# A change to a kernel

A Trainium2 kernel in Tile. Each change is traced through the code before it is run; then its result is given, and at the end why.

## The inputs

From the reference program:

~~~python
D_MODEL = 1024
BATCH = 1
SEQ = 2048
DEPTH = 1
GRID_W = 64
CTX_LEN = 256
HG_DIM = 128
HG_WIDTH = D_MODEL // 2
HG_HEADS = HG_WIDTH // HG_DIM
MLP_WIDTH = D_MODEL - HG_WIDTH
MLP_HEADS = 4
MLP_DIM = MLP_WIDTH // MLP_HEADS
MLP_CHUNK = 128
SCAN_CHUNK = 32
MIX_WIDTH = HG_WIDTH + MLP_WIDTH
PROJ_WIDTH = 5 * HG_WIDTH + 2 * MLP_WIDTH
D_FF = 2816
CONV_W = 3
EPS = 1e-6
kernel_name = "hybrid_hgrn2_gmlp_dit_prefix"
_drawn_inputs = setup_inputs
def setup_inputs(seed: int = 0) -> dict:
    key = jax.random.key(seed)
    ks = jax.random.split(key, 22)
    nrm = jax.random.normal
    L, D, F = DEPTH, D_MODEL, D_FF
    return {
        "x": nrm(ks[0], (BATCH, SEQ, D), jnp.float32),
        "c": nrm(ks[1], (BATCH, D), jnp.float32),
        "ctx": nrm(ks[2], (BATCH, CTX_LEN, D), jnp.float32),
        "c_ctx": nrm(ks[3], (D,), jnp.float32),
        "w_ada": nrm(ks[4], (L, D, 6 * D), jnp.float32) * (0.5 * D ** -0.5),
        "b_ada": nrm(ks[5], (L, 6 * D), jnp.float32) * 0.02,
        "norm_mix": 1.0 + 0.1 * nrm(ks[6], (L, D), jnp.float32),
        "norm_ffn": 1.0 + 0.1 * nrm(ks[7], (L, D), jnp.float32),
        "w_in": nrm(ks[8], (L, D, PROJ_WIDTH), jnp.float32) * D ** -0.5,
        "lb_logits_fwd": nrm(ks[9], (L, HG_WIDTH), jnp.float32),
        "lb_logits_bwd": nrm(ks[10], (L, HG_WIDTH), jnp.float32),
        "hg_norm": 1.0 + 0.1 * nrm(ks[11], (L, HG_WIDTH), jnp.float32),
        "sgu_norm_g": 1.0 + 0.1 * nrm(ks[12], (L, MLP_WIDTH), jnp.float32),
        "sgu_norm_b": 0.02 * nrm(ks[13], (L, MLP_WIDTH), jnp.float32),
        "w_spatial": nrm(ks[14], (L, MLP_HEADS, MLP_CHUNK, MLP_CHUNK), jnp.float32) * MLP_CHUNK ** -0.5,
        "b_spatial": 1.0 + 0.1 * nrm(ks[15], (L, MLP_HEADS, MLP_CHUNK), jnp.float32),
        "w_out": nrm(ks[16], (L, MIX_WIDTH, D), jnp.float32) * MIX_WIDTH ** -0.5,
        "w_up": nrm(ks[17], (L, D, 2 * F), jnp.float32) * D ** -0.5,
        "conv_w": nrm(ks[18], (L, CONV_W, CONV_W, F), jnp.float32) / CONV_W,
        "conv_b": 0.02 * nrm(ks[19], (L, F), jnp.float32),
        "w_down": nrm(ks[20], (L, F, D), jnp.float32) * F ** -0.5,
        "norm_final": 1.0 + 0.1 * nrm(ks[21], (D,), jnp.float32),
    }
def setup_inputs(seed=0):
    import zlib
    import numpy as np
    out = dict(_drawn_inputs(seed))
    spreads = {}
    factors = {'ctx': 200.0,
     'c_ctx': 123.725,
     'hg_norm': 3.737,
     'sgu_norm_g': 3.804,
     'sgu_norm_b': 25.181,
     'b_spatial': 3.641,
     'conv_b': 8.0}
    for name, (base, spread) in spreads.items():
        noise = np.random.default_rng([zlib.crc32(name.encode()), seed]).standard_normal(out[name].shape)
        drawn = base * np.exp(spread * noise) if base else spread * noise
        out[name] = __import__('jax').numpy.asarray(drawn.astype(out[name].dtype))
    for name, factor in factors.items():
        out[name] = (out[name] * factor).astype(out[name].dtype)
    return out
~~~

## The kernel

This version passes the check below. Parts that the changes do not touch are left out, as marked.

~~~python
from contextlib import ExitStack, nullcontext
import numpy as np
import concourse.bass as bass
from concourse import mybir
from concourse.masks import make_identity
from concourse._compat import with_exitstack
F32 = mybir.dt.float32
F32R = mybir.dt.float32r
BF16 = mybir.dt.bfloat16
U8 = mybir.dt.uint8
AF = mybir.ActivationFunctionType
ALU = mybir.AluOpType
# ... lines 13 to 18 stand in the diff
TH = SEQ // 2
NCH = TH // P
CTX = 256
HW = 512
NH = 4
FF = 2816
NF = FF // P
GW = 64
RH = TH // GW
EPS = 1e-6
LV = [1, 2, 4, 8, 16, 32, 64]
AL = 512
LATE = (5, 6, 7)
LAST = (4, 6, 5, 7)
def level_masks():
    i = np.arange(P)
    m = []
    for b in LV:
        same = (i[:, None] // (2 * b)) == (i[None, :] // (2 * b))
        opp = (i[:, None] // b) != (i[None, :] // b)
        m.append(same & opp)
    m.append(np.eye(P, dtype=bool))
    return np.ascontiguousarray(np.stack(m, 1).reshape(P, 8 * P).astype(np.float32))
def view(t, off, dims):
    return bass.AP(t.tensor, t.offset + off, [list(t.ap[0])] + [list(d) for d in dims])
class Tensor:
    def __init__(self, engine):
        self.engine, self.t = engine, 0.0
    def matmul(self, out, lhsT, rhs, **kw):
# ... lines 48 to 54 stand in the diff
        return self.engine.transpose(out, in_, identity)
class Kept:
    def __init__(self, engine, pin):
        self.engine, self.pin = engine, pin
    def __getattr__(self, name):
        f = getattr(self.engine, name)
        return lambda *a, **kw: self.pin(f(*a, **kw))
@with_exitstack
def tile_trunk(ctx, tc, x, c, cx, c_ctx, w_ada, b_ada, norm_mix, norm_ffn, w_in, hg_norm, sgu_g, sgu_b,
               w_sp, b_sp, w_out, w_up, conv_w, conv_b, w_down, norm_final, masks, out):
    nc = tc.nc
    V, S, G, T = nc.vector, nc.scalar, nc.gpsimd, Tensor(nc.tensor)
    ld = nc.sync.dma_start
    st = nc.sync.dma_start
    pin = tc.keep_in_program_order
    x = x[0]
    w_ada, w_in, w_out, w_up, w_down = w_ada[0], w_in[0], w_out[0], w_up[0], w_down[0]
    cst = ctx.enter_context(tc.tile_pool(name="cst", bufs=1))
    dr = ctx.enter_context(tc.tile_pool(name="dr", bufs=1, space=DRAM))
    ident = cst.tile([P, P], F32, name="ident")
    make_identity(nc, ident)
    ones_r = cst.tile([P, P], F32R, name="ones_r")
    nc.gpsimd.tensor_scalar(out=ones_r, in0=ident, scalar1=0.0, scalar2=1.0, op0=ALU.mult, op1=ALU.add)
    ones = ones_r.bitcast(F32)
    vec = cst.tile([P, 50], F32, name="vec")
    taps = cst.tile([P, 9 * NF], F32, name="taps")
    mhalf = cst.tile([P, 8], F32, name="mhalf")
    G.memset(mhalf, -0.5)
    nmix, nffn, hgn, sgg, sgb, cvb = (vec[:, 0:8], vec[:, 8:16], vec[:, 16:20], vec[:, 20:24], vec[:, 24:28], vec[:, 28:50])
    a1 = cst.tile([P, 2, 8], F32, name="a1")
    s1 = cst.tile([P, 2, 8], F32, name="s1")
    a2 = cst.tile([P, 8], F32, name="a2")
    s2 = cst.tile([P, 8], F32, name="s2")
    cs2 = cst.tile([P, 8, 2], F32, name="cs2")
    g_d = dr.tile([2, D], F32, name="g_d")
    oT_d = [dr.tile([P, NK, TH], F32, name=f"oT{hh}") for hh in range(2)]
    xh_d = dr.tile([P, NK, TH], F32, name="xh_d")
    xl_d = dr.tile([P, NK, TH], F32, name="xl_d")
    wo_d = dr.tile([P, NK, 2, D], F32, name="wo_d")
    wd_d = [dr.tile([P, 2, D], F32, name=f"wd{j}") for j in range(NF // 2)]
    xn_d = [dr.tile([P, D], F32, name=f"xn{i}") for i in range(2 * NCH)]
    def rstd(pool, ss, n, scale, bias=EPS, keep=lambda i: i, out=None):
# ... lines 97 to 101 left out
    def split(hi, lo, raw, eng=None, keep=lambda i: i):
        keep(S.copy(hi, raw))
        (eng or G).tensor_sub(lo, raw, hi.bitcast(F32))
    def mm3(ps, lhi, llo, rhi, rlo, first, last):
        T.matmul(ps, lhi, rhi, start=first, stop=False)
        T.matmul(ps, lhi, rlo, start=False, stop=False)
        T.matmul(ps, llo, rhi, start=False, stop=last)
    class Pump:
        def __init__(self):
            self.tasks, self.soon, self.at = [], [], 0.0
        def add(self, g):
            self.tasks.append(g)
        def later(self, fn, wait):
            self.soon.append((T.t + wait, fn))
        def step(self):
            while self.tasks:
                try:
                    wait = next(self.tasks[0])
                except StopIteration:
                    self.tasks.pop(0)
                    continue
                self.at = T.t + wait
                return
        def slot(self):
            due = [fn for at, fn in self.soon if at <= T.t]
            self.soon = [e for e in self.soon if e[0] > T.t]
            for fn in due:
                fn()
            if self.tasks and T.t >= self.at:
                self.step()
        def drain(self):
            while self.tasks:
                self.step()
        def flush(self):
            while self.soon:
                todo, self.soon = self.soon, []
                for _, fn in todo:
                    fn()
    hg_q, bg_q = Pump(), Pump()
    def slot():
        hg_q.slot()
        bg_q.slot()
    es1, esh, esk, esw = ExitStack(), ExitStack(), ExitStack(), ExitStack()
    with es1:
        ps = es1.enter_context(tc.tile_pool(name="ps1", bufs=1, space=PSUM, reuse_waits="tile"))
        p1 = es1.enter_context(tc.tile_pool(name="p1", bufs=1, reuse_waits="tile"))
        pm = es1.enter_context(tc.tile_pool(name="pm", bufs=1, reuse_waits="tile"))
        pk = esk.enter_context(tc.tile_pool(name="pk", bufs=1, side="right", reuse_waits="tile"))
        ph = esh.enter_context(tc.tile_pool(name="ph", bufs=1, side="right", reuse_waits="tile"))
# ... lines 151 to 157 stand in the diff
        def bank(tag):
            return ps.tile([P, 512], F32, tag=tag, name=tag, bufs={"pj": 3, "sc": 2, "mi": 3}[tag])
        def keep_busy(n):
            t = bank("pj")
            for i in range(n):
                T.matmul(t[:, :P], ident, ident, start=True, stop=True)
        def raw_tile():
            return p1.tile([P, D], F32, tag="raw", name="raw", bufs=3)
        w_raw, w_free = {}, [0, 1]
        def load_raw(key):
            raw = raw_tile().rearrange("p (k c) -> p k c", c=P)
            ld(raw, w_in[:, key[0]:key[0] + P].rearrange("(k p) c -> p k c", p=P))
            w_raw[key] = raw
        def split_w(key, eng=V):
            if key not in w_raw:
                load_raw(key)
            raw, at = w_raw.pop(key), w_free.pop(0)
            hi = p1.tile([P, NK, P], F32R, tag=f"whi{at}", name="whi", align_bytes=AL)
            lo = p1.tile([P, NK, P], F32R, tag=f"wlo{at}", name="wlo", align_bytes=AL)
            split(hi, lo, raw, eng)
            return hi, lo, at
        def x_sums():
            return pm.tile([P, 8], F32, tag="xss", name="xss", bufs=2)
        def x_square(xs, ss, i0=0, keep=pin):
            for i, xt in enumerate(xs):
                jk = pm.tile([P, D], BF16, tag="acc", name="xjk")
                keep(S.activation(jk, xt, AF.Square, accum_out=ss[:, i0 + i:i0 + i + 1]))
        def x_scale(xs, ss, keep=pin):
            r = rstd(pm, ss[:, :len(xs)], len(xs), 1.0 / D, keep=keep)
            for i, xt in enumerate(xs):
                keep(V.tensor_scalar(out=xt, in0=xt, scalar1=r[:, i:i + 1], scalar2=None, op0=ALU.mult))
        def x_mod(pt, which, k, hi, lo, n, eng):
            fl = pm.tile([P, 512], F32, tag="sig", name="xfl", bufs=2)
            V.tensor_scalar(out=fl[:, :n], in0=pt, scalar1=a1[:, which, k:k + 1], scalar2=s1[:, which, k:k + 1],
                            op0=ALU.mult, op1=ALU.add)
            S.activation(hi, pt, AF.Identity, bias=s1[:, which, k:k + 1], scale=a1[:, which, k:k + 1])
            eng.tensor_sub(lo, fl[:, :n], hi.bitcast(F32))
        def rows_of(src, t0, n):
            return [src[(t0 + i) * P:(t0 + i + 1) * P, :] for i in range(n)]
        cc = pm.tile([P, 2, 8], F32, name="cc")
        ld(cc[:, 0, :], c[0].rearrange("(p k) -> p k", k=8))
        ld(cc[:, 1, :], c_ctx.rearrange("(p k) -> p k", k=8))
        sg = pm.tile([P, 2, 8], F32, name="sg")
        wv = w_ada.rearrange("(p k) e -> p k e", k=8)
        wts, rows, pa, nxt = {}, {}, {}, {}
        pct = [bank("mi"), bank("mi"), bank("mi"), bank("sc")]
        xc = [raw_tile() for i in range(2)]
        acc = ph.tile([P, 2, 512], F32, tag="qs", name="acc")
# ... lines 206 to 211 left out
        bc = pm.tile([P, 16], F32, name="bc")
        def ada_products(g, k0, k1):
            if k0 == 0:
                pa[g] = bank("pj")
            for k in range(k0, k1):
                T.matmul(pa[g][:2, :], cs2[:, k, :], wts[g, k // 4][:, k % 4, :], start=(k == 0), stop=(k == 7))
        def ada_rows(g, tag):
            rows[g] = pm.tile([2, 512], F32, tag=tag, name="rows", bufs=2)
            S.copy(rows[g], pa.pop(g)[:2, :])
# ... lines 221 to 229 left out
        def ada_ones(w, to, o):
            for j in range(4):
                T.matmul(to[:, o + 2 * j:o + 2 * j + 2], acc[:, w, j * P:(j + 1) * P], ones[:, :2], start=True, stop=True)
            put_ada(1, to[:, o:o + 8].rearrange("p (j u) -> p u j", u=2)[:, :1, :], w, w + 1)
        def put_ada(g, cols, w0, w1):
            sl = slice(4 * (g % 2), 4 * (g % 2) + 4)
            dst = (s1, a1)[g // 2][:, w0:w1, sl]
            V.tensor_add(dst, cols, view(bc, 4 * g, [[0, w1 - w0], [1, 4]]))
            if g > 1:
                V.tensor_mul(dst, dst, view(vec, sl.start, [[0, w1 - w0], [1, 4]]))
        chl = pk.tile([P, NK, CTX], F32R, tag="F", name="ch", align_bytes=AL)
        cll = ph.tile([P, NK, CTX], F32R, tag="Q", name="cl", align_bytes=AL)
        def ctx_mod(k):
            pt = pct[k // 2][:, (k % 2) * 256:(k % 2) * 256 + 256]
            sc, sh = a1[:, 1, k:k + 1], s1[:, 1, k:k + 1]
            fl = pm.tile([P, 512], F32, tag="sig", name="xfl", bufs=2)
            if k < 4 or k == LAST[1]:
                S.activation(fl[:, :CTX], pt, AF.Identity, bias=sh, scale=sc)
                S.copy(chl[:, k, :], fl[:, :CTX])
            else:
                S.activation(chl[:, k, :], pt, AF.Identity, bias=sh, scale=sc)
                V.tensor_scalar(out=fl[:, :CTX], in0=pt, scalar1=sc, scalar2=sh, op0=ALU.mult, op1=ALU.add)
            V.tensor_sub(cll[:, k, :], fl[:, :CTX], chl[:, k, :].bitcast(F32))
        opened = {}
        def ctx_products(c, ks):
            hi, lo, _ = nxt[c, CTX]
            pj = opened[c, CTX]
            for k in ks:
                mm3(pj[:, :CTX], hi[:, k, :], lo[:, k, :], chl[:, k, :], cll[:, k, :], k == 0, False)
        xg = [ph.tile([P, D], F32, tag=t, name="xg", bufs=2) for t in ("vt", "vt", "sgt", "sgt")]
        x_rows = [x[i * P:(i + 1) * P, :] for i in range(2 * NCH)]
        with tc.manual_schedule():
# ... lines 262 to 264 left out
            vr = pm.tile([66, P], F32, tag="gu", name="vr", bufs=2)
# ... lines 266 to 279 left out
            small = bank("sc")
# ... lines 281 to 315 left out
            for c in (0, HW):
                opened[c, CTX] = bank("pj")
# ... lines 318 to 324 left out
        def x_first(g0, xs):
            for k in range(NK):
                pt = bank("mi")
                for i in range(4):
                    pin(T.transpose(pt[:, i * P:(i + 1) * P], xs[i][:, k * P:(k + 1) * P], ident))
                sl = slice(g0 * P, g0 * P + 512)
                x_mod(pt, 0, k, xh[:, k, sl], xl[:, k, sl], 512, V)
# ... lines 332 to 334 left out
        def x_start():
            xk = [pk.tile([P, 2, D], F32, tag="K", name="xk", bufs=2, align_bytes=AL) for i in range(2)]
# ... lines 337 to 340 left out
                for i in range(2 * q, 2 * q + 2):
                    pin(ld(xs[i], x_rows[4 + i]))
                if q:
                    x_scale(xg, ss)
                yield 2.0 + 3.0 * q
            for i, w in enumerate(x_first(0, xg)):
                if i in (1, 2):
                    x_square(xs[2 * i - 2:2 * i], ss2, 2 * i - 2)
                if i == 3:
                    x_scale(xs, ss2)
                yield w
            done.add("x0a")
            yield 3.0
            yield from x_first(4, xs)
        def x_second():
            xk = pk.tile([P, 2, D], F32, tag="K", name="xk2", bufs=2, align_bytes=AL)
            sp = pk.tile([P, 4, 512], F32R, tag="K", name="sp", bufs=2, align_bytes=AL)
            xs = [xk[:, 0, :], xk[:, 1, :]]
            n = 0
            for g in range(0, NCH, 2):
                for i in range(2):
                    ld(xs[i], x_rows[NCH + g + i])
                yield 6.0
                ss = x_sums()
                x_square(xs, ss)
                x_scale(xs, ss)
                yield 6.0
                for k in range(0, NK, 2):
                    pt = bank("mi")
                    for kk in range(2):
                        for i in range(2):
                            o = kk * 256 + i * P
                            pin(T.transpose(pt[:, o:o + P], xk[:, i, (k + kk) * P:(k + kk + 1) * P], ident))
                    b = 2 * (n % 2)
                    n += 1
                    for kk in range(2):
                        sl = slice(kk * 256, kk * 256 + 256)
                        x_mod(pt[:, sl], 0, k + kk, sp[:, b, sl], sp[:, b + 1, sl], 256, V if kk else G)
                    for t, d in ((0, xh_d), (1, xl_d)):
                        st(d[:, k:k + 2, g * P:g * P + 256], sp[:, b + t, :].bitcast(F32).rearrange("p (k c) -> p k c", k=2))
                    yield 2.2
        def misc():
# ... lines 383 to 389 stand in the diff
            bsb = pm.tile([P, NH, P], F32, tag="nt", name="bsb", bufs=2)
            ld(bsb, b_sp[0:1].broadcast_to([P, NH, P]))
            yield 5.0
            pv = bank("mi")
            for h in range(NH):
                T.transpose(pv[:, h * P:(h + 1) * P], wsr[:, h, :], ident)
            V.tensor_copy(wsT, pv.rearrange("p (h q) -> p h q", q=P))
            yield 2.5
            pv = bank("mi")
            for h in range(NH):
                T.matmul(pv[:, h * P:(h + 1) * P], ones, wsT[:, h, :], start=True, stop=True)
            for h in range(NH):
                V.scalar_tensor_tensor(out=rh[:, h, :], in0=pv[:, h * P:(h + 1) * P], scalar=sgb[:, h:h + 1],
                                       in1=bsb[:, h, :], op0=ALU.mult, op1=ALU.add)
            yield 0.0
        def conv_taps():
            cw = conv_w[0].rearrange("a b (f p) -> (a b f) p", p=P)
            for i in range(2):
                tr = pm.tile([99, P], F32, tag="nt", name="tr", bufs=2)
                ld(tr, cw[i * 99:(i + 1) * 99, :])
                yield 5.0
                pv = bank("mi")
                T.transpose(pv[:, :99], tr, ident[:99, :99])
                V.tensor_copy(taps[:, i * 99:(i + 1) * 99], pv[:, :99])
        def level_update(arr, W, B, tot, kk):
            n = W // (2 * B)
            nb = W // B
            o = view(arr, 0, [[2 * B, n], [W + B, 2], [1, B]])
            if kk:
                t = view(tot, nb + 1, [[2, n], [-(nb + 1), 2], [0, B]])
            else:
                t = view(tot, 1, [[2, n], [nb - 1, 2], [0, B]])
            if B < 4 and not kk:
                o = view(arr, 0, [[W + B, 2], [2 * B, n], [1, B]])
                t = view(tot, 1, [[nb - 1, 2], [2, n], [0, B]])
            V.tensor_mul(o, o, t)
        def next_tot(tot, W, B):
            nb = W // B
            od = B in (1, 4, 16, 64)
            t2 = ph.tile([P, 2 * (W // (2 if od else 4))], F32, tag=f"T{int(od)}", name="tot")
            t2 = t2[:, :nb].rearrange("p (d n) -> p d n", d=2)
            pin(V.tensor_mul(t2, tot[:, :, 0::2], tot[:, :, 1::2]))
            return t2
        def run_banks(banks, peek=None):
            keys = [(b[0], b[2]) for b in banks]
            tail = [(peek, 512)] if peek is not None else []
            for i, (col, n0, n, sink, pre) in enumerate(banks):
# ... lines 437 to 444 left out
                hi, lo, at = nxt[keys[i]]
# ... lines 446 to 448 left out
                pj = pj or bank("pj")
                sl = slice(n0, n0 + n)
                for k in ks:
                    if k and n == 512:
                        slot()
                    T.matmul(pj[:, :n], hi[:, k, :], hiT[:, k, sl], start=(k == 0), stop=False)
                    T.matmul(pj[:, :n], hi[:, k, :], loT[:, k, sl], start=False, stop=False)
                    T.matmul(pj[:, :n], lo[:, k, :], hiT[:, k, sl], start=False, stop=(k == NK - 1))
# ... lines 457 to 462 left out
        def sink_gate(F, K, d_t, d_k):
            def f(n0, n, pj):
                S.activation(F[:, d_t, n0:n0 + n], pj, AF.Sigmoid)
                S.activation(K[:, d_k, n0:n0 + n], pj, AF.Sigmoid, scale=-1.0)
            return f
        def sink_gate_x(F, K, d_t, d_k):
            def f(n0, n, pj):
                S.activation(F[:, d_t, n0:n0 + n], pj, AF.Sigmoid)
                if d_k == 0:
                    o = view(K, n0, [[TH + 1, 2], [2, n // 2]])
                else:
                    o = view(K, n0 + TH, [[1 - TH, 2], [2, n // 2]])
                S.activation(o, pj.rearrange("p (m h) -> p h m", h=2), AF.Sigmoid, scale=-1.0)
            return f
        def level_keys(K, B, tot, K2=None):
            W, nb = TH, TH // B
            K2 = K2 if K2 is not None else pk.tile([P, 2, W], F32, tag="K", name="K2", bufs=2, align_bytes=AL)
            if B == P // 2:
                n = W // (2 * B)
                src = [[2 * B, n], [B, 2], [1, B]]
                t = view(tot, nb + 1, [[2, n], [-(nb + 1), 2], [0, B]])
                V.tensor_mul(view(K2, 0, [[2 * B, n], [W + B, 2], [1, B]]), view(K, 0, src), t)
                S.copy(view(K2, W, [[2 * B, n], [B - W, 2], [1, B]]), view(K, W, src))
                return K2
            n = W // (4 * B)
            for row, (o, step, t0, ts) in enumerate(((0, 3 * B, nb + 1, 1 - nb), (B, B, 0, nb + 3))):
# ... lines 489 to 491 left out
                e.tensor_mul(view(K2, row * W + o, src), view(K, o, src), view(tot, t0, [[4, n], [ts, 2], [0, B]]))
                o2, step2 = (B, B) if row == 0 else (0, 3 * B)
                src = [[4 * B, n], [step2, 2], [1, B]]
                keep(S.copy(view(K2, row * W + o2, src), view(K, W + o2, src)))
            return K2
        def sink_v(vt):
            def f(n0, n, pj):
                vc = pm.tile([P, 512], F32, tag="vv", name="vv", bufs=2)
                S.copy(vc[:, :n], pj)
                def g():
                    pt = bank("mi")
                    for i in range(n // P):
                        T.transpose(pt[:, i * P:(i + 1) * P], vc[:, i * P:(i + 1) * P], ident)
                    S.copy(vt[:, n0:n0 + n], pt[:, :n])
                hg_q.later(g, 2.2)
            return f
        def ctx_state(h, F, K, vt):
            one = view(ones, 0, [[0, CTX]])
            for d, at, step in ((1, 2 * CTX - 1, -1), (0, 0, 1)):
                run = view(F, at, [[step, CTX]])
                V.tensor_tensor_scan(out=run, data0=run, data1=one, initial=1.0, op0=ALU.mult, op1=ALU.mult)
                o = view(K, (1 - d) * (CTX + 1), [[1, CTX - 1]])
                V.tensor_mul(o, o, view(F, d * (CTX + 1), [[1, CTX - 1]]))
            yield 5.0
            pt = bank("mi")
            for d in range(2):
                for i in range(2):
                    o = (2 * d + i) * P
                    T.transpose(pt[:, o:o + P], K[:, d, i * P:(i + 1) * P], ident)
            kt = ph.tile([P, 512], F32, tag="on", name="ckt", bufs=2)
            S.copy(kt, pt)
            yield 2.0
            pd = bank("mi")
# ... lines 525 to 529 left out
            S.copy(hf[h], pd[:, :P])
            S.copy(hb[h], pd[:, P:2 * P])
# ... lines 532 to 539 left out
        cS = ph.tile([P, 4, CTX], F32, tag="S", name="cS")
        cf = ph.tile([P, NCH + 1, P], F32, tag="fs", name="cf")
        cb = ph.tile([P, NCH + 1, P], F32, tag="bst", name="cb")
        sets = [(cS[:, 0:2, :], cS[:, 2:4, :], view(cb, 0, [[1, CTX]])),
                (view(cf, 0, [[CTX, 2], [1, CTX]]), view(cf, 2 * CTX, [[CTX, 2], [1, CTX]]), view(cb, CTX, [[1, CTX]]))]
# ... lines 545 to 548 left out
        for h in range(NH):
            F, K, vt = sets[h % 2]
            def pre(h=h):
                if h >= 2:
                    need(hg_q, ("ctx", h - 2))
                if h:
                    F, K, vt = sets[(h - 1) % 2]
                    hg_q.add(marked(ctx_state(h - 1, F, K, vt), ("ctx", h - 1)))
            banks += tile_banks(0 * HW + h * P, lambda F=F, K=K: sink_gate(F, K, 1, 0), CTX, pre)
            banks += tile_banks(1 * HW + h * P, lambda F=F, K=K: sink_gate(F, K, 0, 1), CTX)
# ... lines 559 to 566 left out
        def sgu(hh, h):
# ... lines 568 to 573 left out
            def su(n0, n, pj):
                u[n0] = pm.tile([P, 512], F32, tag="gu", name="gu", bufs=2)
                S.activation(u[n0], pj, AF.Gelu)
                both(n0)
            def sv(n0, n, pj):
                gv = pm.tile([P, 512], F32, tag="vv", name="gv", bufs=2)
                S.activation(gv, pj, AF.Gelu)
                def ln():
                    pt = bank("mi")
                    for i in range(4):
                        T.transpose(pt[:, i * P:(i + 1) * P], gv[:, i * P:(i + 1) * P], ident)
                    bs = pm.tile([P, 4, 6], F32, tag="bs", name="bs", bufs=2)
                    mv = pm.tile([P, 4, 2], F32, tag="mv", name="mv", bufs=2)
# ... lines 587 to 589 left out
                    r = rstd(pm, mv[:, :, 1], 4, 1.0)
                    nt = pm.tile([P, 512], F32, tag="nt", name="nt", bufs=2)
# ... lines 592 to 594 left out
                    def mix():
                        pz = bank("mi")
# ... lines 597 to 599 left out
                        V.scalar_tensor_tensor(out=nt.rearrange("p (c q) -> p c q", q=P),
                                               in0=pz.rearrange("p (c q) -> p c q", q=P), scalar=sgg[:, h:h + 1],
                                               in1=view(rh, h * P, [[0, 4], [1, P]]), op0=ALU.mult, op1=ALU.add)
# ... lines 603 to 608 left out
        def gate_later(hh, h, g0, on, r, sg):
            at = {"key": (hh, h), "to": (hh, h, g0, on, sg), "r": r}
            gates.append(at)
            hg_q.later(lambda: o_scale(at), 4.0)
            hg_q.later(lambda: gate_now(at), 7.5)
        def o_scale(at):
            r, on = at.pop("r", None), at["to"][3]
            if r is not None:
                V.tensor_mul(on.rearrange("p (c q) -> p c q", q=P), on.rearrange("p (c q) -> p c q", q=P),
                             view(r, 0, [[1, 4], [0, P]]))
        def gate_now(at):
            if at in gates:
                o_scale(at)
                gates.remove(at)
                o_gate(*at["to"])
        def gates_done():
            while gates:
                gate_now(gates[0])
        def o_tile():
            return ph.tile([P, 512], F32, tag="on", name="on", bufs=2)
        def o_norm(o):
            ss = ph.tile([P, 4], F32, tag="oss", name="oss", bufs=2)
            for i in range(4):
                jk = ph.tile([P, P], BF16, tag="ojk", name="ojk", bufs=2)
                S.activation(jk, o[:, i * P:(i + 1) * P], AF.Square, accum_out=ss[:, i:i + 1])
            return rstd(ph, ss, 4, 1.0 / P, out=ph.tile([P, 8], F32, tag="rk", name="rk", bufs=2))
        def o_gate(hh, h, g0, on, sg):
            pt = bank("mi")
            for i in range(4):
                T.transpose(pt[:, i * P:(i + 1) * P], on[:, i * P:(i + 1) * P], ident)
            ot = pm.tile([P, 512], F32, tag="ot", name="ot", bufs=2)
            V.scalar_tensor_tensor(out=ot, in0=pt, scalar=hgn[:, h:h + 1], in1=sg[:, g0:g0 + 512],
                                   op0=ALU.mult, op1=ALU.mult)
            st(oT_d[hh][:, h, g0:g0 + 512], ot)
        def chain(states, reverse, h0, tot):
            if not reverse:
                S.copy(states[:, 0, :], h0)
                for i in range(NCH):
                    o = h0 if i == NCH - 1 else states[:, i + 1, :]
                    V.scalar_tensor_tensor(out=o, in0=states[:, i, :], scalar=tot(i), in1=states[:, i + 1, :],
                                           op0=ALU.mult, op1=ALU.add)
            else:
                S.copy(states[:, NCH, :], h0)
                for i in range(NCH - 1, -1, -1):
# ... lines 653 to 680 stand in the diff
            K2 = pk.tile([P, 2, TH], F32, tag="K", name="K2", bufs=2, align_bytes=AL)
# ... lines 682 to 718 stand in the diff
                yield 4.2
            if (hh, h) == (1, NH - 1):
                wo_early("F")
            kt = pk.tile([P, 2, TH], F32, tag="K", name="kt", bufs=2, align_bytes=AL)
            for d in range(2):
                for g in range(0, TH, 512):
                    pt = bank("mi")
                    for i in range(4):
                        o = g + i * P
                        T.transpose(pt[:, i * P:(i + 1) * P], K[:, d, o:o + P], ident)
                    S.copy(kt[:, d, g:g + 512], pt)
            if (hh, h) == (1, NH - 1):
                wo_early("K")
            done.add((hh, h, "keys"))
            yield 2.5
            gates_done()
            fs = ph.tile([P, NCH + 1, P], F32, tag="fs", name="fs")
            bs_ = ph.tile([P, NCH + 1, P], F32, tag="bst", name="bs_")
            for d, dst, o in ((0, fs, 1), (1, bs_, 0)):
                for g in range(0, NCH, 4):
                    pd = bank("mi")
                    for i in range(4):
                        sl = slice((g + i) * P, (g + i + 1) * P)
                        T.matmul(pd[:, i * P:(i + 1) * P], kt[:, d, sl], vt[:, sl], start=True, stop=True)
                    S.copy(dst[:, o + g:o + g + 4, :], pd.rearrange("p (c t) -> p c t", t=P))
            if (hh, h) == (1, NH - 1):
                wo_early("K")
            yield 1.0
            chain(fs, False, hf[h], lambda i: tot[:, 1, i:i + 1])
            if hh == 1:
                chain(bs_, True, hb[h], lambda i: tot[:, 0, i:i + 1])
            else:
                S.copy(tb0[h], tot[:, 0, :])
                st(dh_d[h], bs_[:, :NCH, :].rearrange("p c t -> p (c t)"))
                st(qb_d[h], Q[:, 0, :])
                st(sg_d[h], sgt)
            yield 7.0 if hh == 1 else 4.0
            on = []
            for g in range(0, NCH, 4):
                po = bank("mi")
                for i in range(4):
                    ch = g + i
                    sl = slice(ch * P, (ch + 1) * P)
                    o = po[:, i * P:(i + 1) * P]
                    T.matmul(o, sc[:, ch, :], vt[:, sl], start=True, stop=False)
                    T.matmul(o, Q[:, 1, sl], fs[:, ch, :], start=False, stop=(hh == 0))
                    if hh == 1:
                        T.matmul(o, Q[:, 0, sl], bs_[:, ch + 1, :], start=False, stop=True)
                if hh == 1:
                    if g == 0:
                        gates_done()
                    on.append(o_tile())
                    S.copy(on[-1], po)
                    on[-1] = on[-1], o_norm(on[-1])
                else:
                    ot = pm.tile([P, 512], F32, tag="ot", name="op", bufs=2)
                    S.copy(ot, po)
                    st(op_d[h][:, g * P:g * P + 512], ot)
                yield 1.0
            for g in range(len(on)):
                gate_later(hh, h, g * 512, *on[g], sgt)
# ... lines 780 to 783 left out
        def wo_early(tag):
            wo_load(pk.tile([P, 2, D], F32R, tag=tag, name="wo", bufs=2 if tag == "K" else 1, align_bytes=AL))
        def deferred(h):
            Qb = ph.tile([P, 2, TH], F32, tag="Q", name="Qb", align_bytes=AL)[:, 0, :]
            sgt = ph.tile([P, NCH + 1, P], F32, tag="fs", name="sgb")[:, :NCH, :].rearrange("p c t -> p (c t)")
            op = ph.tile([P, TH], F32, tag="S", name="op")
            bs_ = ph.tile([P, NCH + 1, P], F32, tag="bst", name="bs2")
            ld(bs_[:, :NCH, :], dh_d[h].rearrange("p (c t) -> p c t", t=P))
# ... lines 792 to 797 left out
            on = []
            for g in range(0, NCH, 4):
                po = bank("mi")
# ... lines 801 to 803 left out
                sl = slice(g * P, g * P + 512)
                if g == 0:
                    gates_done()
                on.append(o_tile())
                V.tensor_add(on[-1], po, op[:, sl])
                on[-1] = on[-1], o_norm(on[-1])
                yield 1.0
            for g in range(2):
                gate_later(0, h, g * 512, *on[g], sgt)
        def ada_block(e):
            col = 2 * D + e * 512
            acc = pm.tile([P, 512], F32, tag="acc", name="acc")
# ... lines 816 to 825 left out
            pa = bank("mi")
            hf_ = e % 2
            if e in (0, 1, 6, 7):
                T.matmul(pa[:1, :], ones[:, :1], acc, start=True, stop=True)
                gr = pm.tile([P, 512], F32, tag="ot", name="gr", bufs=2)
                S.copy(gr[:1, :], pa[:1, :])
                st(g_d[e // 6:e // 6 + 1, hf_ * 512:hf_ * 512 + 512], gr[:1, :])
            else:
                for j in range(4):
                    T.matmul(pa[:, 2 * j:2 * j + 2], acc[:, j * P:(j + 1) * P], ones[:, :2], start=True, stop=True)
# ... lines 836 to 841 left out
        def w_out_ops():
            for n in range(2):
                cl = slice(n * 512, n * 512 + 512)
                g = pm.tile([P, 512], F32, tag="acc", name="g1")
                ld(g, g_d[0:1, cl].broadcast_to([P, 512]))
                for k in range(NK):
                    raw = raw_tile().rearrange("p (a c) -> p a c", a=2)
                    hi, w = raw[:, 0, :], raw[:, 1, :]
# ... lines 850 to 854 left out
                    else:
                        split(hi.bitcast(F32R), w.bitcast(F32R), w, V)
                        st(wo_d[:, k, :, cl], raw)
                    yield 1.5
        def w_down_ops():
            for n in range(2):
                cl = slice(n * 512, n * 512 + 512)
                g = pm.tile([P, 512], F32, tag="acc", name="g2")
                ld(g, g_d[1:2, cl].broadcast_to([P, 512]))
                for j in range(NF // 2):
# ... lines 865 to 867 left out
                    pin(V.tensor_mul(raw, raw, view(g, 0, [[0, 2], [1, 512]])))
                    st(wd_d[j][:, :, cl], raw)
                    yield 2.0
        def silu(dst, scale):
            def f(n0, n, pj):
                t = pm.tile([P, 512], F32, tag="sig", name="sig", bufs=2)
# ... lines 874 to 876 left out
        def head(hh, h):
# ... lines 878 to 880 left out
            def pre_v():
# ... lines 882 to 885 left out
                t["sgt"] = ph.tile([P, TH], F32, tag="sgt", name="sgt", bufs=2)
                t["vt"] = ph.tile([P, TH], F32, tag="vt", name="vt", bufs=2)
            def pre_q():
                if prev[0] >= 0:
                    need(hg_q, (prev[0], prev[1], "diag"))
                t["qs"] = ph.tile([P, TH], F32, tag="qs", name="qs")
            def pre_g():
# ... lines 893 to 902 left out
                t["K"] = pk.tile([P, 2, TH], F32, tag="K", name="K", bufs=2, align_bytes=AL)
            def post():
                hg_q.add(marked(hg(hh, h, t["F"], t["K"], t["qs"], t["vt"], t["sgt"]), (hh, h, "end")))
# ... lines 906 to 910 left out
            ff = tile_banks(0 * HW + h * P, lambda: sink_gate_x(t["F"], t["K"], 1, 0), TH, pre_g)
            fb = tile_banks(1 * HW + h * P, lambda: sink_gate_x(t["F"], t["K"], 0, 1))
# ... lines 913 to 942 left out
        for item in "f1 v2 b1 f2 u2 b2 f3 v3 u3 b3".split():
# ... lines 944 to 947 left out
            elif item[0] == "b":
# ... lines 949 to 969 left out
        def open_wo():
# ... lines 971 to 977 left out
            def load():
# ... lines 979 to 982 left out
                for n in range(2):
                    sl = slice(n * 512, n * 512 + 512)
                    for k in range(early, NK):
                        if k in LATE:
                            ld(wo[k][:, 1, sl].bitcast(F32), wo_d[:, k, 0, sl])
                        else:
                            ld(wo[k][:, :, sl].bitcast(F32), wo_d[:, k, :, sl])
# ... lines 990 to 1009 left out
        for n in range(2):
            sl = slice(n * 512, n * 512 + 512)
            for k in LATE:
                t = wo[k][:, :, sl]
                split(t[:, 0], t[:, 1], t[:, 1].bitcast(F32), V, pin)
    esx, esp = ExitStack(), ExitStack()
    pb = ctx.enter_context(tc.tile_pool(name="pb", bufs=1, reuse_waits="tile"))
    px = esx.enter_context(tc.tile_pool(name="px", bufs=1, reuse_waits="tile"))
    ps2 = esp.enter_context(tc.tile_pool(name="ps2", bufs=1, space=PSUM, reuse_waits="tile"))
    NR = 4
    xah = pb.tile([P, NR, 4, 512], F32R, tag="xah", name="xah", align_bytes=AL)
    xal = pb.tile([P, NR - 1, 4, 512], F32R, tag="xal", name="xal", align_bytes=AL)
# ... lines 1022 to 1042 left out
    class Unit:
# ... lines 1044 to 1055 left out
        def prep(self, i):
# ... lines 1057 to 1059 left out
            hi, lo = self.A[i]
# ... lines 1061 to 1063 left out
            split(hi, lo, (a11, a12, self.s2, a11, a21, a12, a22)[i])
            if i == 0:
                G.tensor_sub(a21, a11, a21)
            elif i == 1:
                pin(G.tensor_sub(self.s2, a22, a21))
            elif i == 2:
                G.tensor_add(a11, self.s2, a11)
            elif i == 3:
# ... lines 1072 to 1098 left out
    with tc.tile_pool(name="po", bufs=1, reuse_waits="tile") as po:
        def second_norm(hh, g0, xs, ss, bank_, first, step):
# ... lines 1101 to 1104 left out
            cl = slice(g0 // 2 * P, g0 // 2 * P + P)
            for k in range(4):
# ... lines 1107 to 1113 left out
                for kk, dims in ((0, [[7 * P, 2], [1, P]]), (1, [[4 * P, 2], [1, P]])):
                    kq = k + 4 * kk
                    pin(S.activation(view(fl, kk * P, dims),
                                     pt[:, kk * 256:kk * 256 + 256].rearrange("p (i c) -> p i c", c=P),
                                     AF.Identity, bias=s2[:, kq:kq + 1], scale=a2[:, kq:kq + 1]))
                pin(V.tensor_sub(fl[:, 3:5, :], view(fl, 7 * P, [[-2 * P, 2], [1, P]]), view(fl, 0, [[7 * P, 2], [1, P]])))
                V.tensor_sub(fl[:, 2, :], fl[:, 5, :], fl[:, 3, :])
                V.tensor_sub(fl[:, 6, :], fl[:, 1, :], fl[:, 2, :])
                hi = px.tile([P, 7, P], F32R, tag="yst", name="yst", bufs=2)
                a = b = 0
                if hh == 0:
                    a, b = NR, NR - 1
                    S.copy(xah[:, :, k, cl], fl[:, :a, :])
                    V.tensor_sub(xal[:, :, k, cl], fl[:, :b, :], xah[:, :b, k, cl].bitcast(F32))
                    V.tensor_sub(yf[:, b:a, :], fl[:, b:a, :], xah[:, b:a, k, cl].bitcast(F32))
                split(hi[:, a:, :], yf[:, a:7, :], fl[:, a:7, :], V)
                st(yd[hh][:, 0, a:, k, cl], hi[:, a:, :].bitcast(F32))
                st(yd[hh][:, 1, b:, k, cl], fl[:, b:7, :])
                yield step
        tiles = [(0, g) for g in range(NCH)] + [(1, g) for g in range(NCH)]
# ... lines 1134 to 1197 left out
    B = [[xah[:, i] if i < NR else None, xal[:, i] if i < NR - 1 else None] for i in range(7)]
# ... lines 1199 to 1201 left out
        B[i][w] = yf[:, n]
# ... lines 1203 to 1208 left out
    for i in range(4):
        V.memset(view(gp[i], 0, [[(RH + 1) * RW, 2], [1, RW]]), 0.0)
        V.memset(view(gp[i], 0, [[RW, RH + 2], [RW - 1, 2]]), 0.0)
    def g_rows(hh, f, n2):
        return view(gp[f % 4], (1 + 2 * n2) * RW + 1, [[4 * RW, 4], [RW, 2], [1, GW]])
    def v_cols(hh, f, n2):
        return view(vals[hh, f], hh * GW + n2 * P, [[2 * P, 4], [1, P]])
# ... lines 1216 to 1224 left out
    def conv(hh, f, e):
# ... lines 1226 to 1228 left out
        if hh:
            S.copy(cp[:, :GW], e[:, 0, :])
# ... lines 1231 to 1248 left out
        if hh == 0:
            pin(S.activation(vt[:, :TH - GW], cp[:, :TH - GW], AF.Gelu))
            S.copy(e[:, 0, :], cp[:, TH - GW:])
# ... lines 1252 to 1289 left out
    def after(u, i, p):
# ... lines 1291 to 1294 left out
        if i in (0, 2, 3):
            S.copy(u.u2 if i == 2 else u.u, p)
            return
        c, n2, add = {1: (0, 0, u.u), 4: (1, 1, u.u), 5: (0, 1, None), 6: (1, 0, u.u2)}[i]
        if kind == "g":
# ... lines 1300 to 1302 left out
            if i == 5:
                S.copy(o, quad(p, kind))
# ... lines 1305 to 1336 left out
    def down(pd, n, i, first, last):
        mh, ml, wh, wl = ops[n]
        sl = slice(i * P, (i + 1) * P)
        mm3(pd, mh[:, sl], ml[:, sl], wh, wl, first, last)
# ... lines 1341 to 1354 left out
    for n, (u, i) in enumerate(prods):
# ... lines 1356 to 1363 left out
        elif i == 4:
            u.z = zbank()
        p = zbank() if i == 1 else u.z if i in (4, 6) else u.x
        hi, lo = u.A[i]
        order = [(k, 0, t) for k in range(4) for t in range(2)] + [(k, 1, 0) for k in range(4)]
        for m, (k, w, t) in enumerate(order):
            T.matmul(p, (hi, lo)[w][:, k, :], B[i][t][:, k, :], start=(m == 0 and i in (0, 1, 4)),
# ... lines 1371 to 1390 left out
        if n in (NP - 4, NP - 3, NP - 2):
            j = n - NP + 4
            if j == 0:
                mhl = pb.tile([P, 3, 2, TH], F32R, tag="xal", name="mhl", align_bytes=AL)
# ... lines 1395 to 1402 left out
    V = Kept(nc.vector, pin)
    def banks():
        return [ps3.tile([P, 512], F32, tag="dn", name="dn", bufs=8) for i in range(NCH)]
    pds = banks()
    for n in range(3):
        for i in range(NCH):
# ... lines 1409 to 1411 left out
    sT = pb.tile([P, NR * 4 * 512], F32, tag="xah", name="sT", align_bytes=AL)
# ... lines 1413 to 1415 left out
    odd += [pd_.tile([P, 2, 512], F32, name=f"odd{i}") for i in range(5, NCH)]
    even = [pd_.tile([P, 2, 512], F32, name=f"even{i}") for i in range(NCH)]
# ... lines 1418 to 1431 left out
    def load(n):
# ... lines 1433 to 1436 left out
        elif q == 1:
            ra[n] = get(mr(), a_src(0, 1, j)), get(wr(), b_src(1, 0, j))
            rb[n] = get(mr(), a_src(1, 0, j)), get(wr(), b_src(0, 1, j))
        elif q == 2:
            ra[n] = sS[:, j, :], sTj(j)
            rb[n] = get(mr(), a_src(0, 0, j)), get(wr(), b_src(1, 1, j))
        elif q == 3:
            ra[n] = sS[:, j, :], sTj(j)
            rb[n] = get(mr(), a_src(0, 1, j)), None
        elif q == 4:
            ra[n] = get(mr(), a_src(0, 0, j)), get(wr(), b_src(1, 1, j))
            rb[n] = get(mr(), a_src(1, 0, j)), get(wr(), b_src(0, 1, j))
        elif q == 5:
            ra[n] = sS[:, j, :], get(wr(), b_src(1, 1, j))
            rb[n] = None, get(wr(), b_src(1, 0, j))
        elif q == 6:
# ... lines 1453 to 1464 left out
    def prepare(n):
# ... lines 1466 to 1477 left out
        elif q == 2:
            V.tensor_sub(S_, S_, a2_)
            V.tensor_sub(T_, b2, T_)
        elif q == 3:
            V.tensor_sub(S_, a2_, S_)
        elif q == 5:
# ... lines 1484 to 1498 left out
        V.scalar_tensor_tensor(out=t, in0=t, scalar=r[:, 0:1], in1=nf, op0=ALU.mult, op1=ALU.mult)
        st(out[ti * P:(ti + 1) * P, :], t)
    xts, odd_ss = {}, {}
    def odd_rows(i):
# ... lines 1503 to 1506 left out
        V.tensor_scalar(out=odd_ss[i][:, 1:2], in0=odd_ss[i][:, 1:2], scalar1=D * EPS, scalar2=None, op0=ALU.add)
        if i == NCH - 1:
# ... lines 1509 to 1515 left out
    def odd_out(i):
        o, r = odd[i], roots[i]
        if i < NCH - 1:
            row_out(NCH + i, flat(o), r)
            return
        V.scalar_tensor_tensor(out=o[:, 0, :], in0=o[:, 0, :], scalar=r[:, 0:1], in1=nf[:, :512],
                               op0=ALU.mult, op1=ALU.mult)
        S.mul(o[:, 1, :], o[:, 1, :], r[:, 0:1])
        for n in (1, 0):
            st(out[(NCH + i) * P:(NCH + i + 1) * P, n * 512:n * 512 + 512], o[:, n, :])
    side = []
    def sums_behind(q, i):
# ... lines 1528 to 1530 left out
        elif q == 3:
# ... lines 1532 to 1535 left out
        elif q == 4:
            def f():
                V.tensor_add(o[:, 1, :], o[:, 1, :], o[:, 0, :])
                xts[i] = get(mr(), xn_d[NCH + i])
# ... lines 1540 to 1542 left out
            if i == NCH - 1:
                side.extend([lambda: odd_rows(i - 1), lambda: odd_rows(i)])
        elif q == 5:
# ... lines 1546 to 1550 left out
    def evict(q, i, pd):
        o, e = odd[i], even[i]
        if q in (0, 2):
            pin(S.copy(o[:, q // 2, :], pd))
        elif q in (1, 5):
            V.tensor_add(e[:, q // 5, :], pd, e[:, q // 5, :])
        elif q in (3, 4):
# ... lines 1558 to 1567 left out
    for n in range(3, 7 * NJ - NB):
# ... lines 1569 to 1571 left out
        if n in range(4, 4 + NCH):
# ... lines 1573 to 1587 left out
        for i in range(NCH):
# ... lines 1589 to 1595 left out
    for i in range(NCH):
# ... lines 1597 to 1601 left out
    odd_out(NCH - 1)
_INS = ["x", "c", "ctx", "c_ctx", "w_ada", "b_ada", "norm_mix", "norm_ffn", "w_in", "hg_norm", "sgu_norm_g", "sgu_norm_b",
        "w_spatial", "b_spatial", "w_out", "w_up", "conv_w", "conv_b", "w_down", "norm_final"]
def kernel(**inputs):
# ... lines 1606 to 1611 left out
    args = [nc.dram_tensor(n, a.shape, mybir.dt.from_np(a.dtype), kind="ExternalInput").ap() for n, a in arrays.items()]
# ... lines 1613 to 1617 left out
~~~

## The check

Each version is built for the chip and then run in the instruction-level simulator with its race detector on. The run must end, and the outputs must be finite and agree with the reference within bounds. A version can fail by a data race, a semaphore race, a deadlock, NaN or inf, wrong values, a read of memory that it has not written, or a refusal by the build. The simulator fills memory that was never written with NaN and refuses most reads of bytes that still belong to an earlier tile. Tile gives a tile its slot at its first write; tiles of one tag take their slots in the order in which the code first writes them, while other ready work may be reordered; a deadlock over slots is found when the kernel is built. The race detector takes semaphore waits and drains, with what follows from them, as order. Queue order serves between TensorE's matmuls and transposes, except in the row-tile case below; on another engine it does not order a compute instruction's write after an earlier compute instruction's read, whatever the distance. It also counts as data races, when nothing orders them, two engines on one PSUM bank and 32-partition quadrant, reads included; two matmuls from different row tiles of one tiling mode into one bank and quadrant; and two Pool instructions in which different Q7 cores both read or both write the same 16 partitions, the cores being counted from each operand's start partition. A wait on an engine's compute instruction covers its earlier compute instructions. Most reads of SBUF or PSUM bytes last written under another tensor's name are refused, padding included.

## Change 1, to the kernel above

~~~diff
--- before.py
+++ after.py
@@ -13,6 +13,8 @@
 PSUM = bass.MemoryType.PSUM
 DRAM = bass.MemoryType.DRAM
 P = 128
+HB = 64
+QB = 32
 D = 1024
 NK = D // P
 SEQ = 2048
@@ -48,7 +50,8 @@
         n = 1
         for _, count in rhs.ap[1:]:
             n *= count
-        self.t += n / 2400 + 0.0135 if rhs.dtype == F32R else 2 * max(0.112, n / 1200 + 0.005)
+        m = lhsT.ap[-1][1] / P
+        self.t += n / 2400 + 0.0135 if rhs.dtype == F32R else 2 * m * max(0.112 * m, n / 1200 + 0.005)
         return self.engine.matmul(out, lhsT, rhs, **kw)
     def transpose(self, out, in_, identity):
         self.t += 0.109
@@ -151,7 +154,7 @@
         wa = [p1.tile([P, NK, TH], F32, tag=t, name="wa", align_bytes=AL) for t in ("xl", "xh")]
         wsT = pm.tile([P, NH, P], F32, name="wsT")
         rh = pm.tile([P, NH, P], F32, name="rh")
-        msk = pm.tile([P, 8, P], U8, name="msk")
+        msk = pm.tile([P, 8, HB], U8, name="msk")
         hf = [pm.tile([P, P], F32, name=f"hf{h}") for h in range(NH)]
         hb = [pm.tile([P, P], F32, name=f"hb{h}") for h in range(NH)]
         tb0 = [pm.tile([P, NCH], F32, name=f"tb0_{h}") for h in range(NH)]
@@ -383,7 +386,8 @@
             for l in range(0, 8, 4):
                 mf = pm.tile([P, 4, P], F32, tag="gu", name="mf", bufs=2)
                 ld(mf, masks.rearrange("p (l j) -> p l j", j=P)[:, l:l + 4, :])
-                V.tensor_copy(msk[:, l:l + 4, :], mf)
+                for e in (0, HB):
+                    V.tensor_copy(msk[e:e + HB, l:l + 4, :], mf[e:e + HB, :, e:e + HB])
             yield 1.0
             wsr = pm.tile([P, NH, P], F32, tag="nt", name="wsr", bufs=2)
             ld(wsr, w_sp[0].rearrange("h p q -> p h q"))
@@ -653,28 +657,23 @@
                     o = h0 if i == 0 else states[:, i, :]
                     V.scalar_tensor_tensor(out=o, in0=states[:, i + 1, :], scalar=tot(i), in1=states[:, i, :],
                                            op0=ALU.mult, op1=ALU.add)
-        def column_sums(to, hi, lo):
-            T.matmul(to, ones_r, hi, start=True, stop=False)
-            T.matmul(to, ones_r, lo, start=False, stop=True)
+        def column_sums(to, prod):
+            for e in range(0, P, QB):
+                T.matmul(view(to[e:e + QB], e % HB, [[HB, NCH], [1, QB]]), ones[:, :QB],
+                         view(prod, e, [[P, NCH], [1, QB]]), start=True, stop=True)
         def hg(hh, h, F, K, qs, vt, sgt):
             Q = ph.tile([P, 2, TH], F32, tag="Q", name="Q", align_bytes=AL)
-            kd = Q[:, 0, :]
+            kd = ph.tile([P, TH], F32, tag="S", name="kd")
             V.tensor_add(kd, K[:, 0, :], K[:, 1, :])
             V.tensor_mul(kd, kd, qs)
-            kh = ph.tile([P, TH], F32R, tag="S", name="kh")
-            kl = ph.tile([P, TH], F32R, tag="T1", name="kl")
-            S.copy(kh, kd)
             V.tensor_mul(Q[:, 1, :], qs, F[:, 1, :])
-            V.tensor_sub(kl, kd, kh.bitcast(F32))
             V.tensor_mul(Q[:, 0, :], qs, F[:, 0, :])
             yield 6.5
-            pbs = [bank("sc") for g in range(2)]
-            for g in range(2):
-                sl = slice(g * 512, g * 512 + 512)
-                column_sums(pbs[g], kh[:, sl], kl[:, sl])
-            sc = ph.tile([P, NCH, P], F32, tag="S", name="sc")
-            for g in range(2):
-                S.copy(sc[:, 4 * g:4 * g + 4, :], pbs[g].rearrange("p (c t) -> p c t", t=P))
+            pb = bank("sc")
+            column_sums(pb, kd)
+            cs_ = ph.tile([P, NCH + 1, P], F32, tag="fs", name="fs")[:, :NCH // 2, :].rearrange(
+                "p c (u t) -> p (c u) t", t=HB)
+            S.copy(cs_, pb.rearrange("p (c t) -> p c t", t=HB))
             done.add((hh, h, "diag"))
             yield 1.6
             gates_done()
@@ -682,37 +681,34 @@
             kn = K2[:, 0, :]
             V.tensor_mul(view(kn, 0, [[1, 2], [2, TH // 2]]), view(K, 1, [[-1, 2], [2, TH // 2]]),
                          view(Q, 0, [[TH + 1, 2], [2, TH // 2]]))
-            knl = ph.tile([P, TH], F32R, tag="T1", name="knl")
-            knh = [ph.tile([P, 512], F32R, tag="on", name="knh", bufs=2) for g in range(2)]
-            for g in range(2):
-                sl = slice(g * 512, g * 512 + 512)
-                S.copy(knh[g], kn[:, sl])
-                V.tensor_sub(knl[:, sl], kn[:, sl], knh[g].bitcast(F32))
             yield 3.2
             tot = F
             for l, B in enumerate(LV):
-                dims = [[2 * B, P // (2 * B)], [TH + B, 2], [1, B]]
-                if B < 4:
-                    dims = [[TH + B, 2], [2 * B, P // (2 * B)], [1, B]]
-                if B == P // 2:
-                    dims = dims[1:]
-                for g in range(0, NCH, 4):
-                    pb = bank("sc")
-                    if B == 1:
-                        column_sums(pb, knh[g // 4], knl[:, g * P:g * P + 512])
-                    for i in range(4) if B > 1 else ():
-                        off = (g + i) * P
-                        o = pb[:, i * P:(i + 1) * P]
+                pb = bank("sc")
+                pq = pb.rearrange("p (c t) -> p c t", t=HB)
+                M = QB if B == 2 else HB
+                if B == 1:
+                    column_sums(pb, kn)
+                for i in range(NCH) if B > 1 else ():
+                    for e in range(0, P, M):
+                        d = [[TH + B, 2], [2 * B, M // (2 * B)], [1, B]]
+                        o = pq[e:e + M, i, e % HB:e % HB + M]
+                        q = i * P + e
                         if B < 4:
-                            o = view(pb, i * P, [[B, 2], [2 * B, P // (2 * B)], [1, B]])
-                        T.matmul(o, K[:, 0, off:off + P], view(Q, off, dims), start=True, stop=True)
-                    if B == P // 2:
-                        pq = pb.rearrange("p (c t) -> p c t", t=P)
-                        S.copy(sc[:B, g:g + 4, B:], pq[:B, :, B:])
-                        S.copy(sc[B:, g:g + 4, :B], pq[B:, :, :B])
-                        continue
-                    V.copy_predicated(sc[:, g:g + 4, :], view(msk, l * P, [[0, 4], [1, P]]),
-                                      pb.rearrange("p (c t) -> p c t", t=P))
+                            o = view(o, 0, [[B, 2], [2 * B, M // (2 * B)], [1, B]])
+                        elif B < HB:
+                            d = [d[1], d[0], d[2]]
+                        else:
+                            d, q = [[1, B]], i * P + (TH + B) * (e == 0)
+                        T.matmul(o, K[:, 0, i * P + e:i * P + e + M], view(Q, q, d), start=True, stop=True)
+                if B == HB:
+                    sc = ph.tile([P, NCH, P], F32, tag="S", name="sc")
+                    for e in (0, HB):
+                        q = slice(e, e + HB)
+                        S.copy(sc[q, :, q], cs_[q])
+                        S.copy(sc[q, :, HB - e:P - e], pq[q])
+                else:
+                    V.copy_predicated(cs_, view(msk, l * HB, [[0, NCH], [1, HB]]), pq)
                 level_update(Q, TH, B, tot, False)
                 K, K2 = level_keys(K, B, tot, K2), None
                 tot = next_tot(tot, TH, B)
~~~

### Trace

1. The diff in order.
   - Constants `HB = 64` and `QB = 32` are added.
   - `Tensor.matmul` changes its time estimate and now reads `lhsT.ap[-1][1]`.
   - `msk` shrinks from [128, 8, 128] to [128, 8, 64] U8, and its filling copies become two half-partition copies.
   - `column_sums` becomes four fp32 matmuls with 32 output partitions each.
   - In `hg`, `kd` moves from `Q[:, 0, :]` to tag "S", and `kh`, `kl`, `knh`, `knl` go. One "sc" bank replaces two, and `cs_` is a new tile in tag "fs".
   - The level loop uses one "sc" bank of 8 x 64 columns. `sc` (tag "S") is first written at B = 64.

2. Cost model. `m` is the stationary column count over 128: 1 for a 128-column operand, 1/4 for `ones[:, :QB]`, 1/2 for a 64-key block. It moves only `T.t`, and so the pump's emission points. For `cs2[:, k, :]` the last count is 2, a legal index. No operand changes here.

3. Masks. For e = 0, `msk[0:64, l:l+4, :]` takes `mf[0:64, :, 0:64]`; for e = 64, `msk[64:128]` takes `mf[64:128, :, 64:128]`. All 128 partitions and all 8 levels are written over the two trips of l. For levels 1 to 32 every pair lies within one 64-block, so the dropped quadrants are zero in those masks. Level B = 64 does not read its mask. This part holds.

4. `kd` in "S". `V.tensor_add` writes it whole before `tensor_mul` and the matmuls read it. Q row 0 was previously scratch and is now written directly by `qs * F[:, 0]`. Both Q rows are complete before the level loop. The later `sc` needs the same slot, and `kd` has its last reader in the first `column_sums`, well before B = 64. No cycle arises there.

5. Legality of the new matmuls. `ones[:, :QB]` and `view(prod, e, ...)` both start at partition 0 with K = 128, so each uses all the rows and there are no differing row tiles. Outputs start at 0, 32, 64 and 96 with M = 32, or at 0 and 64 with M = 64. These are different column tiles, allowed in one bank. The output spans 512 fp32 columns, or 2 KiB, exactly one bank. Zero regions are per bank and quadrant, and every product has `start=True` with nothing accumulated over it, so cleared bits harm nothing (the Trainium skill, PSUM page).

6. Level indices. For B = 32, i = 0, e = 64: M = 64, `d = [[64, 1], [1056, 2], [1, 32]]`, q = 64. That gives Q row 0 columns 64..95, then row 1 columns 96..127, placed at pb columns 0..63 of partitions 64..127. For B = 64, e = 0: q = i*128 + 1088, meaning Q row 1 from column 64 of the chunk. For e = 64: q = i*128, row 0 columns 0..63. The final copies put these at `sc[0:64, :, 64:128]` and `sc[64:128, :, 0:64]`, while `cs_` fills the diagonal halves. All four quadrants of `sc` are written. The arithmetic is right.

7. Which bytes of `pb` does the first `column_sums(pb, kd)` write? Its output is `view(to[e:e + QB], e % HB, [[HB, NCH], [1, QB]])`:
   - e = 0: partitions 0..31, columns c*64 + 0..31.
   - e = 32: partitions 32..63, columns c*64 + 32..63.
   - e = 64: partitions 64..95, columns c*64 + 0..31.
   - e = 96: partitions 96..127, columns c*64 + 32..63.

   For c = 0 partition 0 holds columns 0..31; for c = 7 it holds 448..479. That is 8 x 32 = 256 of 512 columns per partition. In the same partition, columns 32..63 and so on up to 480..511 receive nothing.

8. What reads it? `S.copy(cs_, pb.rearrange("p (c t) -> p c t", t=HB))` covers all 128 partitions and all 512 columns. Could another write fill the gap? `pb = bank("sc")` is a fresh tile, and between it and the copy stands only `column_sums`. There is no memset and no second matmul. A matmul sets written-bits over its quadrant and output columns, but these columns are outside every output pattern on that quadrant. The 256 remaining words per partition therefore hold an earlier "sc" tile's bytes, such as `small` or the `pct` bank, or nothing. The removed code had `ones_r` as a 128-column stationary operand and a 512-column moving slice, which filled both banks completely.

9. Does later overwriting excuse it? The B = 32 level does replace the off-quadrant blocks of `cs_`, so a chip holding finite leftovers would end with right scores. But the copy itself reads the bytes first, and the check refuses this read if they still belong to an earlier tile.

10. The same gap recurs. At B = 1, `column_sums(pb, kn)` writes half, and `V.copy_predicated(cs_, ..., pq)` takes the whole of `pq`. At B = 2, M = 32: e = 32 writes only columns 32..63 of partitions 32..63, again half. The mask is zero there, yet the data operand spans these bytes. From B = 4 on, M = 64 fills the bank.

11. `cs_` in "fs". It is first written before the `gates_done()` that follows `yield 1.6`, while `deferred` keeps its `sgt` in "fs" until `o_gate` reads it. Could that make a cycle? A gate due after 7.5 can be emitted behind a `cs_` copy reached after 6.5. The copy would then wait for a read emitted later; neither is pinned, and the gate's transposes do not use `cs_`, so ready work may pass. The lines that interleave `deferred` with `hg` are left out. This remains only a possibility.

12. Weighing. Step 8 is met in the first `hg` call on every schedule, while step 11 depends on timing and on unprinted lines. Index arithmetic, masks, row tiles and slot of `kd` hold. The forecast is a refused read of unwritten or stale PSUM at the copy into `cs_`.

Verdict before the run: it reads memory that it has not written, or goes out of bounds (chance of passing: 9 in 100).

### Result

The version read memory that it had not written, or went out of bounds.

~~~text
RuntimeError: Attempt to read data for psum tensor sc_2151 (id: 100) accessed memory that's potentially conflicting with
  - sc_148 (line 162, id: 4)
~~~

## Trying a fix

Steps 7 and 8 found it: `sc_2151` is the fresh `pb`, half filled by `column_sums`, and `sc_148`, from `bank` at line 162, is the earlier tile whose bytes the copy into `cs_` reads. Step 10's B = 1 and B = 2 readers need the same repair.

~~~diff
--- before.py
+++ after.py
@@ -660,6 +660,6 @@
         def column_sums(to, prod):
             for e in range(0, P, QB):
-                T.matmul(view(to[e:e + QB], e % HB, [[HB, NCH], [1, QB]]), ones[:, :QB],
-                         view(prod, e, [[P, NCH], [1, QB]]), start=True, stop=True)
+                T.matmul(view(to[e:e + QB], 0, [[HB, NCH], [1, HB]]), ones[:, :QB],
+                         view(prod, e - e % HB, [[P, NCH], [1, HB]]), start=True, stop=True)
         def hg(hh, h, F, K, qs, vt, sgt):
             Q = ph.tile([P, 2, TH], F32, tag="Q", name="Q", align_bytes=AL)
@@ -687,5 +687,5 @@
                 pb = bank("sc")
                 pq = pb.rearrange("p (c t) -> p c t", t=HB)
-                M = QB if B == 2 else HB
+                M = HB
                 if B == 1:
                     column_sums(pb, kn)
~~~

Each quadrant's sums now span 8 x 64 = 512 columns, and B = 2 fills both 64-partition halves, so every read word of the bank is written. The extra values are finite and lie off the masks, or are replaced by a later level up to B = 32. No space is added. The larger estimates in `T.t` move emission points, so a deadlock or another fault may still show. Chance of passing: 83 in 100.

The patched version passed the check.

The run confirms that filling the bank closes the refused read and that no second fault was hidden behind it; the patched version was not run on a chip. This is a cure: the bytes read are now written. It gives up the 32-key blocks at B = 2, and `column_sums` computes twice as many columns. The two hunks were tested together, so neither is proven alone. The code shows no other place to mend.

## Why change 1 failed

The stated check gives the rule: most reads of bytes that still belong to an earlier tile are refused, whatever becomes of the values afterwards, and the copy into `cs_` is one of them. Before the change, `ones_r` with 128 columns and a 512-column moving slice filled each bank, and the level matmuls filled their 128-column blocks.

By the code a chip's result would not be harmed. The gap is the cross-quadrant part of each 64-block. The masks of levels 1 to 16 are zero there, and level 32 replaces all of it. No run on a chip shows this (not run).

The trace in hindsight. The forecast was right. Steps 7 and 8 decided it, and both hold. The result bears out step 8, which offered `small` or the `pct` bank as the earlier owner; the message shows an earlier "sc" tile but not which one in the code it is. Step 9's claim that level 32 replaces the stale blocks agrees with the code. Step 11 rested on left-out lines. The early write of `cs_` into tag "fs" still stands ahead of `gates_done()` in the patched version, and that version builds and runs. The failing version likewise got as far as a read of data, so no slot deadlock stopped its build.

To carry over. When a matmul that filled a PSUM tile is cut into smaller pieces, list for each range of partitions the columns that the output patterns name and compare them with every later read of the tile, including the data operand of a predicated copy whose mask is zero there.
